# A change to a kernel

A Trainium2 kernel in raw Bass. Each change is traced through the code before it is run; then its result is given, and at the end why.

## The inputs

From the reference program:

~~~python
D_MODEL = 1024
BATCH = 1
SEQ = 512
DEPTH = 2
CHUNK = 64
N_MIXERS = 2
POOL_WINDOWS = (2, 4, 8, 16)
N_POOL_GROUPS = len(POOL_WINDOWS)
POOL_GROUP_DIM = D_MODEL // N_POOL_GROUPS
CONV_WIDTH = 3
D_FF = ((8 * D_MODEL // 3 + 255) // 256) * 256
N_SUB = 3
N_MOD = 3
RMS_EPS = 1e-6
N_POOL_LAYERS = (DEPTH + 1) // 2
N_CONV_LAYERS = DEPTH // 2
DEPTH_2 = 1
GRID_W = 64
CTX_LEN = 256
HEAD_DIM = 128
N_Q_HEADS = 8
N_KV_HEADS = 2
Q_PER_KV = N_Q_HEADS // N_KV_HEADS
Q_BLOCK = 128
ROPE_THETA = 10000.0
GLA_HEADS = 4
GLA_DK = D_MODEL // (2 * GLA_HEADS)
GLA_DV = D_MODEL // GLA_HEADS
GLA_GATE_RANK = 16
GLA_GATE_NORM = 16.0
GLA_CHUNK = 64
D_FF_2 = 4 * D_MODEL
EPS = 1e-6
IN_SIZES = (
    N_KV_HEADS * HEAD_DIM,
    N_KV_HEADS * HEAD_DIM,
    GLA_HEADS * GLA_DK,
    GLA_HEADS * GLA_DV,
    GLA_GATE_RANK,
    GLA_GATE_RANK,
    N_Q_HEADS * HEAD_DIM,
    GLA_HEADS * GLA_DK,
    GLA_HEADS * GLA_DV,
    D_MODEL,
    D_MODEL,
)
N_CTX_GROUPS = 6
def setup_inputs(seed=0):
    out = dict(first_inputs(seed))
    for name, value in second_inputs(seed + 1).items():
        if name != "x":
            out[name + "_2"] = value
    return out
def setup_inputs(seed=0):
    import zlib
    import numpy as np
    out = dict(_drawn_inputs(seed))
    spreads = {}
    factors = {'ctx_2': 3.956,
     'c_ctx_2': 3.236,
     'norm1_2': 8.0,
     'q_norm_2': 8.0,
     'k_norm_2': 8.0,
     'w_gk_fwd_2': 5.098,
     'b_gk_fwd_2': 22.434,
     'w_gk_bwd_2': 4.707,
     'b_gk_bwd_2': 21.472,
     'gla_norm_2': 23.188,
     'norm2_2': 16.267}
    for name, (base, spread) in spreads.items():
        noise = np.random.default_rng([zlib.crc32(name.encode()), seed]).standard_normal(out[name].shape)
        drawn = base * np.exp(spread * noise) if base else spread * noise
        out[name] = jnp.asarray(drawn.astype(out[name].dtype))
    for name, factor in factors.items():
        out[name] = (out[name] * factor).astype(out[name].dtype)
    return out
~~~

## The kernel

This version passes the check below. Parts that the changes do not touch are left out, as marked.

~~~python
from contextlib import ExitStack
import numpy as np
import concourse.bass as bass
from concourse import mybir
P = 128
D = 1024
KD = D // P
T = 512
TC = 256
TA = T + TC
F = 2816
FH = F // P // 2
# ... lines 13 to 15 left out
HD = 128
# ... lines 17 to 22 left out
CH = 128
# ... lines 24 to 32 left out
AX = mybir.AxisListType
# ... lines 34 to 50 stand in the diff
U_FFN = [0, FFN_UNITS + 1, 2 * FFN_UNITS + 1, 3 * FFN_UNITS + 1 + 16]
# ... lines 52 to 59 left out
U_MLP = U_WO + 4
N_UNITS = U_MLP + 32
# ... lines 62 to 70 left out
def host_tables():
    ident = np.eye(P, dtype=np.float32)
    half = HD // 2
    freqs = (10000.0 ** (-np.arange(0, half, 2, dtype=np.float32) / half)).astype(np.float32)
    t = np.arange(T)
    ang = np.stack([(t // GRID_W)[:, None].astype(np.float32) * freqs,
                    (t % GRID_W)[:, None].astype(np.float32) * freqs], axis=1)
    cos = np.zeros((HD, T), np.float32)
    sin = np.zeros((HD, T), np.float32)
    perm = np.zeros((HD, HD), np.float32)
    for d in range(HD):
        ax, ab, f = d // 64, (d // 32) % 2, d % 32
        cos[d] = np.cos(ang[:, ax, f])
        sin[d] = np.sin(ang[:, ax, f]) * (1 if ab else -1)
        perm[d, d ^ 32] = 1
    masks = np.zeros((P, len(LEVELS), P), np.int32)
    j, i = np.arange(P)[:, None], np.arange(P)[None, :]
    for n, s in enumerate(LEVELS):
        masks[:, n] = (j // (2 * s) == i // (2 * s)) & (j // s != i // s)
    keep = np.ones((P, T), np.float32)
    keep[:, ::CH] = 0
    pos = np.arange(16, dtype=np.float32) + 1
    edge = np.stack([np.where(pos < w, np.float32(w) / pos, 1) for w in POOL_WINDOWS])
    edge = np.broadcast_to(edge.astype(np.float32), (P, 4, 16))
    return {"t_ident": ident, "t_perm": perm, "t_cos": cos, "t_sin": sin, "t_masks": masks,
            "t_keep": keep, "t_edge": np.ascontiguousarray(edge)}
class At:
    def __init__(self, base, i=None, stride=0):
        self.base, self.i, self.stride = base, i, stride
# ... lines 100 to 106 left out
    def times(self, n):
        return At(self.base * n, self.i, self.stride * n)
    def half(self):
# ... lines 110 to 113 left out
def wait(eng, sem, at):
    assert at.base > 0 or at.i is None
    if at.base > 0:
        eng.wait_ge(sem, at.v)
def at(n):
    return At(n)
# ... lines 120 to 133 left out
def build(nc, ins, out):
    ctx_ = ExitStack()
    with ctx_:
        def sb(name, shape, dt=F32):
            return ctx_.enter_context(nc.sbuf_tensor(name, shape, dt))
        def psum(name, shape):
            return ctx_.enter_context(nc.psum_tensor(name, shape, F32))
        def sem(name):
            return ctx_.enter_context(nc.semaphore(name))
# ... lines 143 to 145 left out
        X = sb("x_res", [P, KD, T])
        H_HI = sb("h_hi", [P, KD, TA], F32R)
        H_LO = sb("h_lo", [P, KD, TA], F32R)
        IDENT = sb("ident", [P, P])
        ONES_D = sb("ones_d", [P, 2])
# ... lines 151 to 159 stand in the diff
        DIAG = sb("diag", [P, 4, P])
        SSQ = sb("ssq", [P, T])
        FLEX_KB = 86
        FLEX = sb("flex", [P, FLEX_KB * 256])
        FLEX0 = nc.sbuf_base - FLEX_KB * 1024
        def view(name, kb, shape, dt=F32):
# ... lines 166 to 179 stand in the diff
        EDGE = view("pool_edge", 24, [P, 4, 16])
        U_T = [view(f"conv_u{s}", 32 + 3 * s, [P, T + 2]) for s in range(2)]
        C_T = [view(f"conv_c{s}", 38 + 2 * s, [P, T]) for s in range(2)]
# ... lines 183 to 189 stand in the diff
        KEEP = view("keep", 19.5, [P, T])
# ... lines 191 to 234 left out
        STAT = sb("stat", [P, 64])
        PS = psum("ps", [P, 8 * T])
        BANK = [PS[:, b * T:(b + 1) * T] for b in range(8)]
# ... lines 238 to 242 left out
        evac_done = sem("evac_done")
        silu_made = sem("silu_made")
# ... lines 245 to 265 stand in the diff
        rt_made = sem("rt_made")
# ... lines 267 to 283 left out
        cv_3 = sem("cv_3")
# ... lines 285 to 291 stand in the diff
         o_rt, o_rs, o_diag, o_rb, o_xr, o_done, tab3_landed, k_raw, k_sq, k_ms, k_rt, k_rs, k_diag,
# ... lines 293 to 301 stand in the diff
            o_ms o_rt o_rs o_diag o_rb o_xr o_done tab3_landed k_raw k_sq k_ms k_rt k_rs
# ... lines 303 to 342 stand in the diff
                if len(src) == 2:
                    dst = dst.rearrange("p (k g m) -> p k g m", k=kt, g=2)
                    for g in range(2):
                        sp.dma_start(dst[:, :, g, :], src[g]).then_inc(landed[u.slot], 16)
# ... lines 347 to 350 left out
            def ffn(f):
# ... lines 352 to 354 left out
                for half in range(2):
# ... lines 356 to 360 left out
                    each(sp, IN_UNITS, 2, 1, in_unit)
                    def out_unit(m):
# ... lines 363 to 381 stand in the diff
            w_cout = ins["conv_w_out"][0].rearrange("(k p) m -> p k m", p=P)
            each(sp, 8, 0, 0, lambda j: unit(
# ... lines 384 to 386 left out
            each(sp, 4, 0, 2, lambda j: unit(
                j + (U_CONV + 12), KD, 2 * P, w_cout[:, :, bass.ds(j.times(2 * P).v, 2 * P)]))
            ffn(3)
# ... lines 390 to 396 stand in the diff
                for s in range(2):
# ... lines 398 to 401 left out
                    if s == 0:
                        sp.wait_ge(wgk_zero, 1)
# ... lines 404 to 417 left out
            with sp.Fori(1, KD + 1) as i:
                col = lambda c0: bass.ds(At(c0 - P, i, P).v, P)
# ... lines 420 to 425 left out
            def quarter(q):
                for j in range(4):
                    unit(q.times(8) + (U_MLP + j), KD, 2 * P, w_m1[:, :, bass.ds((q.times(D) + 2 * P * j).v, 2 * P)])
                for j in range(4):
                    unit(q.times(8) + (U_MLP + 4 + j), KD, 2 * P,
                         w_m2[:, bass.ds(q.times(KD).v, KD), 2 * P * j:2 * P * (j + 1)])
# ... lines 432 to 440 stand in the diff
            nc.gpsimd.memset(ONES[:], 1.0).then_inc(const_ready, 1)
            nc.gpsimd.memset(ONES_D[:, 0:1], 1.0 / D)
# ... lines 443 to 460 stand in the diff
# ... lines 461 to 463 left out
        def _(act):
            def split_hi(u):
                act.wait_ge(landed[u.slot], (u.half().times(32) + 32).v)
# ... lines 467 to 469 left out
            def squares(r, ready, tiles=range(KD)):
                for k in tiles:
                    ready(k)
                    wait(act, sq_summed, at(KD * r + k - 1))
                    nc.scalar.activation((SA if r == 7 else GT)[k % 2][:], X[:, k, :], ACT.Square).then_inc(sq_made, 1)
# ... lines 475 to 477 left out
            def h_hi(r, g):
                for k in range(KD):
# ... lines 480 to 482 left out
                    nc.scalar.activation(SA[k % 2][:], GT[k % 2][:], ACT.Identity,
                                         bias=MODS[:, 24 * g + k:24 * g + k + 1]).then_inc(h_made, 1)
# ... lines 485 to 488 left out
            def ffn(f):
                for half in range(2):
                    base = U_FFN[f] + half * (IN_UNITS + OUT_UNITS)
                    def in_unit(j):
# ... lines 493 to 496 left out
                        wait(act, evac_done, u - 1)
                        nc.scalar.activation(SA[u.slot][:], BANK[2 * u.slot][:], ACT.Silu).then_inc(silu_made, 1)
                    def out_unit(m):
                        split_hi(m + (base + IN_UNITS + 1))
                        if half and m.i is None and m.base >= OUT_UNITS - 2:
                            squares(FFN_NEXT[f], after_ffn(f), EARLY[m.base])
# ... lines 503 to 520 stand in the diff
                act.wait_ge(pool_mixed, k + 1)
                nc.scalar.copy(H_HI[:, k, 0:T], PH[:, k, :]).then_inc(p_hi_made, 1)
            squares(2, lambda k: act.wait_ge(pool_added, k // 2 + 1) if k < 6 else
# ... lines 524 to 545 left out
            squares(5, lambda k: act.wait_ge(evac_done, U_CONV + 12 + k // 2 + 1))
# ... lines 547 to 551 left out
# ... lines 552 to 562 stand in the diff
            nc.scalar.activation(STAT[:, 0:2], BANK[7][:, 0:2], ACT.Sqrt, bias=EPS_C[:]).then_inc(crt_made, 1)
            for k in range(KD):
                act.wait_ge(ch_made, k + 1)
                nc.scalar.copy(H_HI[:, k, T:TA], SG[k % 2][:, 0:TC]).then_inc(h_hi_made, 1)
# ... lines 567 to 573 left out
            with act.Fori(0, GH_ // 2) as i:
                for s in range(2):
                    hd, u = At(s, i, 2), At(U_G + 3 * s, i, 6)
# ... lines 577 to 583 stand in the diff
                        nc.scalar.activation(T2[:], T2[:], ACT.Exp).then_inc(z_exp, 1)
                        act.wait_ge(z_exp, zd.v)
                        nc.scalar.activation(T2[:], T2[:], ACT.Ln, bias=1.0).then_inc(z_ln, 1)
# ... lines 587 to 616 left out
            with act.Fori(0, NKV) as kv:
                for ui in range(2):
# ... lines 619 to 630 left out
                    for m in range(2):
                        a = At(2 * ui + m, kv, 4)
                        def exp_p(c):
                            act.wait_ge(nb_made, (a.times(4) + (c + 1)).v)
                            nc.scalar.activation(PP[c % 2][:], WIDE[4 + 2 * (c % 2)], ACT.Exp, bias=STAT[:, 34 + c % 2:35 + c % 2],
                                                 scale=STAT[:, 16 + 4 * m + c:17 + 4 * m + c],
                                                 accum_out=STAT[:, 36 + c % 2:37 + c % 2]).then_inc(p_exp, 1)
# ... lines 638 to 666 left out
            def quarter(q, last=False):
                for j in range(4):
# ... lines 669 to 672 left out
                    for m in range(2):
                        nc.scalar.activation(SA[m][:], BANK[2 * u.slot + m][:], ACT.Relu).then_inc(relu_made, 1)
# ... lines 675 to 677 left out
# ... lines 678 to 686 stand in the diff
                dve.wait_ge(hi_done, (u + 1).v)
# ... lines 688 to 727 stand in the diff
                    dve.wait_ge(sq_made, KD * r + k + 1)
                    if k == 0:
                        nc.vector.tensor_copy(SSQ[:], sq[0][:]).then_inc(sq_summed, 1)
                    else:
                        dve.wait_ge(sq_summed, KD * r + k)
                        nc.vector.tensor_tensor(SSQ[:], SSQ[:], sq[k % 2][:], ALU.add).then_inc(sq_summed, 1)
            def rstd_diag(r):
# ... lines 735 to 740 stand in the diff
                if k == 0:
                    dve.wait_ge(rb_made, r + 1)
                nc.vector.scalar_tensor_tensor(dst, X[:, k, :], gain, BANK[5][:], ALU.mult, ALU.mult).then_inc(xr_made, 1)
            def norm_split(r, g, ahead=None, tiles=range(KD)):
# ... lines 745 to 748 left out
                square_sums(r, tiles)
# ... lines 750 to 756 stand in the diff
# ... lines 757 to 762 left out
            def ffn(f):
                for half in range(2):
                    g = FFN_GROUPS[f][half]
                    base = U_FFN[f] + half * (IN_UNITS + OUT_UNITS)
                    q0 = (2 * f + half) * FH
                    def in_unit(j):
# ... lines 769 to 775 stand in the diff
                        dve.wait_ge(evac_done, (u + 1).v)
                        tile = lambda b: b[:, bass.ds(j.v, 1), :].rearrange("p a t -> p (a t)")
# ... lines 778 to 781 left out
# ... lines 782 to 805 stand in the diff
            norm_split(0, 0, None, ())
            ffn(0)
# ... lines 808 to 819 stand in the diff
                dve.wait_ge(h_made, KD + 2 * gi + 2)
                src, dst, s = h, PS_A, 1
                while s < w:
                    nc.vector.tensor_tensor(dst[:, :, s:T], src[:, :, s:T], src[:, :, 0:T - s], ALU.add)
                    nc.vector.tensor_copy(dst[:, :, 0:s], src[:, :, 0:s]).then_inc(pool_step, 1)
                    steps += 1
                    dve.wait_ge(pool_step, steps)
                    src, dst = dst, (PS_B if dst is PS_A else PS_A)
# ... lines 828 to 854 left out
            def cv_unit(j):
# ... lines 856 to 861 left out
# ... lines 862 to 868 stand in the diff
                dve.wait_ge(cv_2, (j + 1).v)
                nc.vector.scalar_tensor_tensor(cv, uu[:, 2:T + 2], tap(2), cv, ALU.mult, ALU.add).then_inc(cv_3, 1)
# ... lines 871 to 963 left out
            def states(hd, d, pb):
# ... lines 965 to 967 left out
                for n, c in enumerate(order):
                    if n == 0:
                        nc.vector.tensor_copy(ST[d][:, c, :], PS[:, pb * T + 3 * DV:pb * T + 4 * DV]).then_inc(st_made, 1)
                    else:
                        dve.wait_ge(st_made, (s0 + n).v)
                        before = order[n - 1]
                        col = before * CH + (CH - 1 if d == 0 else 0)
# ... lines 975 to 1047 left out
                        nc.vector.scalar_tensor_tensor(o, O_N[e], vec("gla_norm_2", e), SG[e][:], ALU.mult, ALU.mult).then_inc(o_done, 1)
# ... lines 1049 to 1069 left out
                nc.vector.scalar_tensor_tensor(K_X[:, h, 0:T], K_RAW[:, h, 0:T], vec("k_norm_2"), BANK[6 + h], ALU.mult, ALU.mult)
                nc.vector.scalar_tensor_tensor(KR[:, h, T:TA], K_RAW[:, h, T:TA], vec("k_norm_2"),
                                               BANK[0][:, TC * h:TC * (h + 1)], ALU.mult, ALU.mult).then_inc(k_x, 1)
# ... lines 1073 to 1084 left out
            with dve.Fori(0, NKV) as kv:
                for ui in range(2):
# ... lines 1087 to 1093 left out
                    nc.vector.tensor_scalar(QX[0][:], BANK[pb], vec("q_norm_2"), None, ALU.mult)
                    nc.vector.tensor_scalar(QX[1][:], BANK[pb + 1], vec("q_norm_2"), None, ALU.mult).then_inc(evac_done, 1)
# ... lines 1096 to 1111 left out
                    for m in range(2):
                        a = At(2 * ui + m, kv, 4)
                        def bias(c):
# ... lines 1115 to 1197 left out
        def _(pe):
            def products(u, kt, tiles, rhs_hi, rhs_lo, ready=None, banks=None, cols=T, bank_cols=0, first=True):
# ... lines 1200 to 1214 left out
                        last = pe.matmul(dst, lo[:, k, c], rhs_hi(k), start=False, stop=(k == kt - 1))
# ... lines 1216 to 1231 stand in the diff
                    last = pe.matmul(BANK[6][:, c:c + 1], SSQ[:, c * P:(c + 1) * P], ONES_D[:, 0:1], start=True, stop=True)
                last.then_inc(ms_made, 1)
                pe.wait_ge(diag_made, 4 * (r + 1))
# ... lines 1235 to 1241 stand in the diff
                    if half == 0:
                        pe.wait_ge(h_ready, H_BASE[FFN_NORM[f]] + 1)
                    def in_unit(j):
                        ready = None
                        if half == 0 and j.base == 0 :
                            ready = lambda k: pe.wait_ge(h_ready, H_BASE[FFN_NORM[f]] + k + 1)
                        products(j + base, KD, 2, h_part(H_HI), h_part(H_LO), ready).then_inc(pe_done, 1)
                    each(pe, IN_UNITS, 2, 1, in_unit)
# ... lines 1250 to 1273 stand in the diff
            pe.wait_ge(lo_done, U_POOL + 1)
# ... lines 1275 to 1302 left out
            norm(5)
# ... lines 1304 to 1314 stand in the diff
            last.then_inc(cms_made, 1)
            pe.wait_ge(cdiag_made, 2)
# ... lines 1317 to 1504 left out
            def quarter(q):
# ... lines 1506 to 1508 left out
                for j in range(4):
                    ready = (lambda k: pe.wait_ge(m_ready, (q.times(8) + (k + 1)).v)) if j == 0 else None
                    products(q.times(8) + (U_MLP + 4 + j), KD, 2, h_part(G_HI), h_part(G_LO), ready).then_inc(pe_done, 1)
# ... lines 1512 to 1538 stand in the diff
~~~

## The check

Each version is built for the chip and then run in the instruction-level simulator with its race detector on. The run must end, and the outputs must be finite and agree with the reference within bounds. A version can fail by a data race, a semaphore race, a deadlock, NaN or inf, wrong values, a read of memory that it has not written, or a refusal by the build. The simulator fills memory that was never written with NaN and refuses most reads of bytes that still belong to an earlier tile.

## Change 1, to the kernel above

~~~diff
--- before.py
+++ after.py
@@ -34,17 +34,16 @@
 IN_SIZES = (NKV * HD, NKV * HD, GH_ * DK, GH_ * DV, RANK, RANK, NQ * HD, GH_ * DK, GH_ * DV, D, D)
 (C_AK, C_AV, C_GK, C_GV, C_LR, _, C_AQ, C_GQ, C_GO, C_GA, C_GG) = (
     int(x) for x in np.cumsum((0,) + IN_SIZES)[:-1])
-VEC_ROWS = {}
+VEC_COLS = {}
 _at = 0
-for _name, _rows in (("c", 8), ("c_2", 8), ("c_ctx_2", 8), ("ada_b", 144), ("norm_g", 48),
-                     ("pool_scale", 8), ("conv_w", 24), ("final_g", 8), ("b_ada_2", 48),
-                     ("norm1_2", 8), ("norm2_2", 8), ("q_norm_2", 1), ("k_norm_2", 1),
+for _name, _cols in (("ada_b", 144), ("b_ada_2", 48), ("norm_g", 48), ("norm1_2", 8), ("norm2_2", 8),
+                     ("pool_scale", 8), ("conv_w", 24), ("final_g", 8), ("q_norm_2", 1), ("k_norm_2", 1),
                      ("b_gk_fwd_2", 4), ("b_gk_bwd_2", 4), ("gla_norm_2", 2)):
-    VEC_ROWS[_name] = (_at, _rows)
-    _at += _rows
+    VEC_COLS[_name] = (_at, _cols)
+    _at += _cols
 NVEC = _at
-NVT = -(-NVEC // P)
-N_VEC_DMAS = sum((a + n - 1) // P - a // P + 1 for a, n in VEC_ROWS.values())
+N_GROUPS = 8
+N_MODS = 24 * N_GROUPS
 IN_UNITS = FH
 OUT_UNITS = KD
 FFN_UNITS = 2 * (IN_UNITS + OUT_UNITS)
@@ -151,9 +150,9 @@
         ONES = sb("ones", [P, P])
         ONES_HD = sb("ones_hd", [P, 1])
         EPS_C = sb("eps_c", [P, 1])
-        VECS = sb("vecs", [P, NVT * P])
-        COND = sb("cond", [P, 24])
-        MODS = sb("mods", [P, 8 * 24 + 16])
+        VECS = sb("vecs", [P, NVEC])
+        MOD_SUMS = sb("mod_sums", [P, N_MODS + 16])
+        MODS = sb("mods", [P, N_MODS + 16])
         GAIN = sb("gain", [P, 9 * KD])
         GATE = sb("gate", [P, 8 * KD])
         RSTD4 = sb("rstd4", [P, 8])
@@ -166,14 +165,12 @@
             return nc.alloc_sbuf_tensor_at(name, shape, dt, offset=FLEX0 + int(kb * 1024))
         G_HI = view("g_hi", 0, [P, FH, T], F32R)
         G_LO = view("g_lo", 22, [P, FH, T], F32R)
-        ADA = [view(f"ada{h}", 44 + 6 * h, [P, 1536]) for h in range(2)]
-        ADA_FIRST = ADA + [view(f"ada_first{n}", 20 + 6 * n, [P, 1536]) for n in range(4)]
-        ACC = view("ada_acc", 56, [P, 3 * D])
+        ADA = [view("ada0", 44, [P, 1, D]), view("ada1", 48, [P, 2, D])]
+        ADA_FIRST = [view(f"ada_first{n}", 8 * n, [P, 2, D]) for n in range(7)] + [view("ada_first7", 76, [P, 2, D])]
+        CTX_W = [view(f"ada_ctx{n}", 76 + 4 * n, [P, D]) for n in range(2)]
+        COND = [view(f"cond{n}", 56 + 4 * n, [P, D]) for n in range(3)]
         SA = [view(f"silu_a{s}", 68 + 2 * s, [P, T]) for s in range(2)]
         GT = [view(f"g_t{s}", 72 + 2 * s, [P, T]) for s in range(2)]
-        ACC_C = view("ada_acc_ctx", 76, [P, 2 * D])
-        X_ROWS = view("x_rows", 0, [P, 4, D])
-        V_ROWS = view("vec_rows", 16, [P, NVT, P])
         PH = view("pool_h", 0, [P, KD, T])
         PS_A = view("pool_a", 16, [P, 2, T])
         PS_B = view("pool_b", 20, [P, 2, T])
@@ -183,7 +180,6 @@
         CV = view("conv_out", 16, [P, KD, T])
         Z_HI = view("z_hi", 0, [P, KD, T], F32R)
         Z_LO = view("z_lo", 16, [P, KD, T], F32R)
-        C_ROWS = view("ctx_rows", 0, [P, 2, D])
         C_X = view("ctx_t", 8, [P, KD, TC])
         O_T = view("gla_out", 0, [P, KD, T])
         MASKS = view("masks", 16, [P, len(LEVELS), P], I32)
@@ -245,21 +241,19 @@
         g_hi_made = sem("g_hi_made")
         g_ready = sem("g_ready")
         ada_landed = [sem(f"ada_landed{h}") for h in range(2)]
-        first_landed = [sem(f"ada_first_landed{n}") for n in range(6)]
+        first_landed = [sem(f"ada_first_landed{n}") for n in range(8)]
+        first_used = sem("ada_first_used")
         ada_used = [sem(f"ada_used{h}") for h in range(2)]
-        acc_cleared = sem("acc_cleared")
-        mod_summed = sem("mod_summed")
         mod_read = sem("mod_read")
         mod_done = sem("mod_done")
         const_ready = sem("const_ready")
-        in_landed = sem("in_landed")
+        in_landed = [sem(f"in_landed{n}") for n in range(4)]
         vec_landed = sem("vec_landed")
+        cond_landed = sem("cond_landed")
+        cond_2_landed = sem("cond_2_landed")
         tab_landed = sem("tab_landed")
-        vec_turned = sem("vec_turned")
-        vec_ready = sem("vec_ready")
+        edge_landed = sem("edge_landed")
         cond_ready = sem("cond_ready")
-        x_turned = sem("x_turned")
-        x_made = sem("x_made")
         sq_made = sem("sq_made")
         sq_summed = sem("sq_summed")
         ms_made = sem("ms_made")
@@ -285,7 +279,7 @@
         cz_made = sem("cz_made")
         z_hi_made = sem("z_hi_made")
         z_ready = sem("z_ready")
-        (c_landed, c_turned, c_made, csq_made, csq_summed, cms_made, crt_made, crs_made, cdiag_made,
+        (c_landed, csq_made, csq_summed, cms_made, crt_made, crs_made, cdiag_made,
          crb_made, cxr_made, ch_made, tab2_landed, wgk_zero, wgk_landed, z_made, z_out, z_min,
          z_exp, z_ln, g_made, b_made, kd_arg, kd_e, eb_made, kd_made, qb_made, kdt_t, kdt_made,
          sp_made, st_made, lv_d, lv_e, lv_k, lv_mm, lv_cp, dg_mm, dg_made, o_mm, o_cp, o_sq, o_ms,
@@ -293,9 +287,9 @@
          k_rb, k_x, k_rot, k_cos, k_sin, k_made, vs_made, q_sq, q_rot, q_rt, q_rs, q_sc, q_cos,
          q_sin, q_made, k_hi_made, k_ready, q_sum, q_hi_made, sc_made, mx_made, nb_made, p_exp,
          p_rr, p_norm, p_t, pt_made, pv_made, at_made, a_hi_made, a_ready, sig_made, y_a, y_g,
-         y_hi_made, y_ready, relu_made, m_hi_made, m_ready, row_t) = (
+         y_hi_made, y_ready, relu_made, m_hi_made, m_ready) = (
          sem(n) for n in """
-            c_landed c_turned c_made csq_made csq_summed cms_made crt_made crs_made
+            c_landed csq_made csq_summed cms_made crt_made crs_made
             cdiag_made crb_made cxr_made ch_made tab2_landed wgk_zero wgk_landed z_made
             z_out z_min z_exp z_ln g_made b_made kd_arg kd_e eb_made kd_made qb_made kdt_t
             kdt_made sp_made st_made lv_d lv_e lv_k lv_mm lv_cp dg_mm dg_made o_mm o_cp o_sq
@@ -303,40 +297,23 @@
             k_diag k_rb k_x k_rot k_cos k_sin k_made vs_made q_sq q_rot q_rt q_rs q_sc q_cos
             q_sin q_made k_hi_made k_ready q_sum q_hi_made sc_made mx_made nb_made p_exp
             p_rr p_norm p_t pt_made pv_made at_made a_hi_made a_ready sig_made y_a y_g
-            y_hi_made y_ready relu_made m_hi_made m_ready row_t
+            y_hi_made y_ready relu_made m_hi_made m_ready
             """.split())
-        out_made = sem("out_made")
         out_sem = sem("out_written")
         def vec(name, n=0):
-            return VECS[:, VEC_ROWS[name][0] + n:VEC_ROWS[name][0] + n + 1]
+            return VECS[:, VEC_COLS[name][0] + n:VEC_COLS[name][0] + n + 1]
         def vecs(name, a, b):
-            return VECS[:, VEC_ROWS[name][0] + a:VEC_ROWS[name][0] + b]
-        def ada_view(g):
-            w = ins["ada_w"][g // 3] if g < 6 else ins["w_ada_2"][0]
-            return w.rearrange("(k p) m -> p k m", p=P), 3 * D * (g % 3)
-        FFN_GROUPS = [(1, 2), (3, 4), (5, 6), (7, None)]
+            return VECS[:, VEC_COLS[name][0] + a:VEC_COLS[name][0] + b]
+        FFN_GROUPS = [(1, 2), (3, 4), (5, 6), (7, 8)]
         FFN_NORM = [0, 2, 3, 5]
         FFN_NEXT = [1, 3, 4, 6]
         EARLY = {OUT_UNITS - 2: range(5), OUT_UNITS - 1: (5, 6)}
         H_BASE = {0: 0, 2: 8, 3: 16, 4: 24, 5: 32, 7: 40, 8: 56}
-        MOD_READ = {g: g + 1 for g in range(6)} | {6: 8, 7: 9}
-        MOD_DONE = {g: 2 * g + 2 for g in range(6)} | {6: 15, 7: 17}
         block = ctx_.enter_context(nc.Block())
         @block.sync
         def _(sp):
-            sp.dma_start(X_ROWS[:], ins["x"][0].rearrange("(c p) d -> p c d", p=P)).then_inc(in_landed, 16)
-            for name, (row, rows) in VEC_ROWS.items():
-                flat = ins[name]
-                while len(flat.shape) > 1:
-                    flat = flat.rearrange("a b c -> (a b) c") if len(flat.shape) == 3 else flat.rearrange("a b -> (a b)")
-                src = flat.rearrange("(r q) -> r q", q=P)
-                done = 0
-                while done < rows:
-                    r = row + done
-                    n = min(rows - done, P - r % P)
-                    sp.dma_start(V_ROWS[r % P:r % P + n, r // P, :], src[done:done + n, :]).then_inc(vec_landed, 16)
-                    done += n
-            sp.dma_start(IDENT[:], ins["t_ident"]).then_inc(tab_landed, 16)
+            for n in range(4):
+                sp.dma_start(X[:, 2 * n:2 * n + 2, :], ins["x"][:, 2 * n:2 * n + 2, :]).then_inc(in_landed[n], 16)
             def unit(u, kt, width, *src):
                 wait(sp, lo_done, u - 1)
                 dst = W_RAW[u.slot][:, 0:kt * width * len(src)]
@@ -363,19 +340,15 @@
                         unit(m + (base + IN_UNITS), FH, P,
                              w_out[:, half * FH:(half + 1) * FH, bass.ds(m.times(P).v, P)])
                     each(sp, OUT_UNITS, 2, 2, out_unit)
-            w, _ = ada_view(0)
-            for n in range(2 * KD):
-                k, h = n // 2, n % 2
-                if n >= 6:
-                    sp.wait_ge(ada_used[h], k - 2)
-                sp.dma_start(ADA_FIRST[n % 6][:], w[:, k, 1536 * h:1536 * (h + 1)]).then_inc(first_landed[n % 6], 16)
+            for n in range(8):
+                sp.dma_start(ADA_FIRST[n][:], ins["ada_t"][:, 2 * n:2 * n + 2, :]).then_inc(first_landed[n], 16)
             w_in0 = ins["ffn_w_in"][0, 0].rearrange("(k p) (g m) -> p k g m", p=P, g=2)
             unit(at(0), KD, P, w_in0[:, :, 0, 0:P], w_in0[:, :, 1, 0:P])
             unit(at(1), KD, P, w_in0[:, :, 0, P:2 * P], w_in0[:, :, 1, P:2 * P])
             ffn(0)
             unit(at(U_POOL), KD, 2 * P, ins["pool_w"][0].rearrange("g (k p) m -> p (g k) m", p=P))
             sp.wait_ge(evac_done, U_POOL)
-            sp.dma_start(EDGE[:], ins["t_edge"]).then_inc(tab_landed, 16)
+            sp.dma_start(EDGE[:], ins["t_edge"]).then_inc(edge_landed, 16)
             ffn(1)
             ffn(2)
             w_cin = ins["conv_w_in"][0].rearrange("(k p) (g m) -> p k g m", p=P, g=3)
@@ -390,7 +363,7 @@
             w2 = ins["w_in_2"][0].rearrange("(k p) m -> p k m", p=P)
             unit(at(U_LR), KD, 2 * RANK, w2[:, :, C_LR:C_LR + 2 * RANK])
             sp.wait_ge(evac_done, U_LR)
-            sp.dma_start(C_ROWS[:], ins["ctx_2"][0].rearrange("(c p) d -> p c d", p=P)).then_inc(c_landed, 16)
+            sp.dma_start(C_X[:], ins["ctx_2"]).then_inc(c_landed, 16)
             sp.dma_start(MASKS[:], ins["t_masks"]).then_inc(tab2_landed, 16)
             sp.dma_start(KEEP[:], ins["t_keep"]).then_inc(tab2_landed, 16)
             with sp.Fori(1, GH_ // 2 + 1) as i:
@@ -432,9 +405,9 @@
             with sp.Fori(0, 3) as i:
                 quarter(At(0, i, 1))
             quarter(at(3))
-            for c in range(4):
-                sp.wait_ge(out_made, c + 1)
-                sp.dma_start(out[c * P:(c + 1) * P, :], X_ROWS[:, c, :]).then_inc(out_sem, 16)
+            for j in range(4):
+                sp.wait_ge(evac_done, N_UNITS - 3 + j)
+                sp.dma_start(out[:, 2 * j:2 * j + 2, :], X[:, 2 * j:2 * j + 2, :]).then_inc(out_sem, 16)
             sp.wait_ge(out_sem, 64)
         @block.gpsimd
         def _(pool):
@@ -443,18 +416,16 @@
             nc.gpsimd.memset(ONES_D[:, 1:2], 1.0 / DV)
             nc.gpsimd.memset(ONES_HD[:], 1.0 / HD).then_inc(const_ready, 1)
             nc.gpsimd.memset(EPS_C[:], EPS).then_inc(const_ready, 1)
-            nc.gpsimd.memset(ACC[:], 0.0).then_inc(acc_cleared, 1)
+            for n in range(2):
+                pool.dma_start(COND[n + 1][:], ins["conds"][n + 1:n + 2, :].broadcast_to([P, D])).then_inc(cond_2_landed, 16)
+            pool.wait_ge(first_used, 16)
             def ada(g, k):
-                w, col = ada_view(g)
-                for h in range(2):
-                    wait(pool, ada_used[h], k + 8 * g)
-                    pool.dma_start(ADA[h][:], w[:, bass.ds(k.v, 1), col + 1536 * h:col + 1536 * (h + 1)]
-                                   .rearrange("p a m -> p (a m)")).then_inc(ada_landed[h], 16)
-            for g in range(1, 8):
-                pool.wait_ge(mod_summed, g)
-                if g == 6:
-                    nc.gpsimd.memset(ACC_C[:], 0.0).then_inc(acc_cleared, 1)
-                nc.gpsimd.memset(ACC[:], 0.0).then_inc(acc_cleared, 1)
+                wait(pool, ada_used[0], k + 8 * (g - 1))
+                pool.dma_start(ADA[0][:], ins["ada_t"][:, bass.ds((k + (24 * g - 8)).v, 1), :]).then_inc(ada_landed[0], 16)
+                if g < N_GROUPS:
+                    wait(pool, ada_used[1], k + 8 * (g - 1))
+                    pool.dma_start(ADA[1][:], ins["ada_t"][:, bass.ds((k.times(2) + 24 * g).v, 2), :]).then_inc(ada_landed[1], 16)
+            for g in range(1, N_GROUPS + 1):
                 ada(g, at(0))
                 with pool.Fori(0, 7) as i:
                     ada(g, At(1, i, 1))
@@ -503,18 +474,21 @@
                     each(act, IN_UNITS, 2, 1, in_unit)
                     each(act, OUT_UNITS, 2, 2, out_unit)
                 squares(FFN_NEXT[f], after_ffn(f), (KD - 1,))
-            act.wait_ge(vec_ready, 1)
-            nc.scalar.activation(COND[:], VECS[:, 0:24], ACT.Silu).then_inc(cond_ready, 1)
-            for k in range(KD):
-                act.wait_ge(x_turned, k + 1)
-                nc.scalar.copy(X[:, k, :], BANK[k % 4][:]).then_inc(x_made, 1)
+            act.dma_start(COND[0][:], ins["conds"][0:1, :].broadcast_to([P, D])).then_inc(cond_landed, 16)
+            act.dma_start(IDENT[:], ins["t_ident"]).then_inc(tab_landed, 16)
+            act.dma_start(VECS[:], ins["vecs"]).then_inc(vec_landed, 16)
+            act.wait_ge(cond_landed, 16)
+            nc.scalar.activation(COND[0][:], COND[0][:], ACT.Silu).then_inc(cond_ready, 1)
             act.wait_ge(const_ready, 3)
-            squares(0, lambda k: act.wait_ge(x_made, k + 1))
+            squares(0, lambda k: act.wait_ge(in_landed[k // 2], 16))
             split_hi(at(0))
             split_hi(at(1))
             root(0)
             h_hi(0, 0)
             ffn(0)
+            act.wait_ge(cond_2_landed, 32)
+            for n in range(2):
+                nc.scalar.activation(COND[n + 1][:], COND[n + 1][:], ACT.Silu).then_inc(cond_ready, 1)
             split_hi(at(U_POOL + 1))
             root(1)
             for k in range(KD):
@@ -552,11 +526,8 @@
             squares(7, lambda k: act.wait_ge(xr_made, KD * 6 + k + 1))
             root(7)
             h_hi(7, 6)
+            act.wait_ge(c_landed, 16)
             for k in range(KD):
-                act.wait_ge(c_turned, 2 * (k // 2) + 2)
-                nc.scalar.copy(C_X[:, k, :], BANK[k // 2][:, TC * (k % 2):TC * (k % 2 + 1)]).then_inc(c_made, 1)
-            for k in range(KD):
-                act.wait_ge(c_made, k + 1)
                 wait(act, csq_summed, at(k - 1))
                 nc.scalar.activation(SG[k % 2][:, 0:TC], C_X[:, k, :], ACT.Square).then_inc(csq_made, 1)
             act.wait_ge(cms_made, 1)
@@ -577,7 +548,7 @@
                     split_hi(u + 1)
                     for d in range(2):
                         zd = hd.times(2) + (d + 1)
-                        bias = VECS[:, bass.ds((hd + VEC_ROWS[("b_gk_fwd_2", "b_gk_bwd_2")[d]][0]).v, 1)]
+                        bias = VECS[:, bass.ds((hd + VEC_COLS[("b_gk_fwd_2", "b_gk_bwd_2")[d]][0]).v, 1)]
                         act.wait_ge(z_made, zd.v)
                         nc.scalar.activation(T1[:], WIDE[6], ACT.Identity, bias=bias).then_inc(z_out, 1)
                         act.wait_ge(z_min, zd.v)
@@ -678,9 +649,6 @@
             with act.Fori(0, 3) as i:
                 quarter(At(0, i, 1))
             quarter(at(3), True)
-            for c in range(4):
-                act.wait_ge(row_t, c + 1)
-                nc.scalar.copy(X_ROWS[:, c, :], PS[:, 2 * T * (c % 2):2 * T * (c % 2 + 1)]).then_inc(out_made, 1)
         @block.vector
         def _(dve):
             def split_lo(u):
@@ -688,40 +656,51 @@
                 n = unit_size(u.base)
                 nc.vector.tensor_tensor(W_LO[u.slot][:, 0:n], W_RAW[u.slot][:, 0:n],
                                         W_HI[u.slot][:, 0:n].bitcast(F32), ALU.subtract).then_inc(lo_done, 1)
+            def mod_column(tile, cond, n):
+                return nc.vector.scalar_tensor_tensor(tile, tile, 1.0, COND[cond][:], ALU.mult, ALU.mult,
+                                                      accum_out=MOD_SUMS[:, bass.ds(n.v, 1)])
             def ada(g, k):
-                for h in range(2):
-                    dve.wait_ge(ada_landed[h], ((k + (8 * g - 7)).times(16)).v)
-                    if h == 0 and k.base == 0:
-                        dve.wait_ge(acc_cleared, g + 1 + (g >= 6))
-                    wait(dve, ada_used[h], k + 8 * g)
-                    acc = ACC[:, 1536 * h:1536 * (h + 1)]
-                    cond = 0 if g < 6 else 8
+                dve.wait_ge(ada_landed[0], (k + (8 * g - 7)).times(16).v)
+                mod_column(ADA[0][:, 0, :], 0 if g < 7 else 1, k + (24 * g - 8)).then_inc(ada_used[0], 1)
+                if g == N_GROUPS:
+                    return
+                dve.wait_ge(ada_landed[1], (k + (8 * g - 7)).times(16).v)
+                for a in range(2):
+                    n = k.times(2) + (24 * g + a)
                     if g == 6:
-                        n = 1536 if h == 0 else 512
-                        acc_c = ACC_C[:, 1536 * h:1536 * h + n]
-                        nc.vector.scalar_tensor_tensor(acc_c, ADA[h][:, 0:n], COND[:, bass.ds((k + 16).v, 1)],
-                                                       acc_c, ALU.mult, ALU.add)
-                    nc.vector.scalar_tensor_tensor(acc, ADA[h][:], COND[:, bass.ds((k + cond).v, 1)],
-                                                   acc, ALU.mult, ALU.add).then_inc(ada_used[h], 1)
+                        nc.vector.scalar_tensor_tensor(CTX_W[a][:], ADA[1][:, a, :], 1.0, COND[2][:], ALU.mult, ALU.mult,
+                                                       accum_out=MOD_SUMS[:, bass.ds((k.times(2) + (N_MODS + a)).v, 1)])
+                    last = mod_column(ADA[1][:, a, :], 0 if g < 6 else 1, n)
+                last.then_inc(ada_used[1], 1)
             def modulation(g):
-                bias = vecs("ada_b", 24 * g, 24 * g + 24) if g < 6 else vecs("b_ada_2", 24 * (g - 6), 24 * (g - 6) + 24)
-                gain = vecs("norm_g", 8 * g, 8 * g + 8) if g < 6 else vecs(("norm1_2", "norm2_2")[g - 6], 0, 8)
-                dve.wait_ge(mod_summed, g + 1)
-                m = MODS[:, 24 * g:24 * g + 24]
-                nc.vector.tensor_tensor(m, BANK[7][:, 0:24], bias, ALU.add).then_inc(mod_read, 1)
+                a, b = (24 * g - 8 if g else 0), (24 * g + 16 if g < N_GROUPS else N_MODS)
+                if g == 0:
+                    dve.wait_ge(first_used, 16)
+                    dve.wait_ge(vec_landed, 16)
+                else:
+                    dve.wait_ge(ada_used[0], 8 * g)
+                    dve.wait_ge(ada_used[1], 8 * min(g, N_GROUPS - 1))
+                add = nc.vector.tensor_tensor(MODS[:, a:b], MOD_SUMS[:, a:b], VECS[:, a:b], ALU.add)
                 if g == 6:
-                    nc.vector.tensor_tensor(MODS[:, 192:208], BANK[7][:, 24:40], bias[:, 0:16], ALU.add).then_inc(mod_read, 1)
-                dve.wait_ge(mod_read, MOD_READ[g])
-                nc.vector.scalar_tensor_tensor(GAIN[:, 8 * g:8 * g + 8], m[:, 8:16], 1.0, gain, ALU.add, ALU.mult).then_inc(mod_done, 1)
-                gate = GATE[:, 8 * g:8 * g + 8]
-                if g in FFN_NORM:
-                    nc.vector.tensor_scalar(gate, m[:, 16:24], 0.5, None, ALU.mult).then_inc(mod_done, 1)
-                elif g == 1:
-                    nc.vector.tensor_tensor(gate, m[:, 16:24], vecs("pool_scale", 0, 8), ALU.mult).then_inc(mod_done, 1)
-                else:
-                    nc.vector.tensor_copy(gate, m[:, 16:24]).then_inc(mod_done, 1)
-                if g == 6:
-                    nc.vector.scalar_tensor_tensor(GAIN[:, 64:72], MODS[:, 200:208], 1.0, gain, ALU.add, ALU.mult).then_inc(mod_done, 1)
+                    add = nc.vector.tensor_tensor(MODS[:, N_MODS:N_MODS + 16], MOD_SUMS[:, N_MODS:N_MODS + 16],
+                                                  VECS[:, 24 * g:24 * g + 16], ALU.add)
+                add.then_inc(mod_read, 1)
+                dve.wait_ge(mod_read, g + 1)
+                if g > 0:
+                    gate, m = GATE[:, 8 * g - 8:8 * g], MODS[:, 24 * g - 8:24 * g]
+                    if g - 1 in FFN_NORM:
+                        last = nc.vector.tensor_scalar(gate, m, 0.5, None, ALU.mult)
+                    elif g - 1 == 1:
+                        last = nc.vector.tensor_tensor(gate, m, vecs("pool_scale", 0, 8), ALU.mult)
+                    else:
+                        last = nc.vector.tensor_copy(gate, m)
+                if g < N_GROUPS:
+                    gain = vecs("norm_g", 8 * g, 8 * g + 8) if g < 6 else vecs(("norm1_2", "norm2_2")[g - 6], 0, 8)
+                    last = nc.vector.scalar_tensor_tensor(GAIN[:, 8 * g:8 * g + 8], MODS[:, 24 * g + 8:24 * g + 16], 1.0,
+                                                          gain, ALU.add, ALU.mult)
+                    if g == 6:
+                        last = nc.vector.scalar_tensor_tensor(GAIN[:, 64:72], MODS[:, N_MODS + 8:N_MODS + 16], 1.0, gain, ALU.add, ALU.mult)
+                last.then_inc(mod_done, 1)
             def square_sums(r, tiles=range(KD)):
                 sq = SA if r == 7 else GT
                 for k in tiles:
@@ -735,6 +714,8 @@
                 dve.wait_ge(rt_made, r + 1)
                 nc.vector.reciprocal(RSTD4[:, 0:4], RSTD4[:, 4:8]).then_inc(rs_made, 1)
                 dve.wait_ge(rs_made, r + 1)
+                if r == 0:
+                    dve.wait_ge(tab_landed, 16)
                 for c in range(4):
                     nc.vector.tensor_scalar(DIAG[:, c, :], IDENT[:], RSTD4[:, c:c + 1], None, ALU.mult).then_inc(diag_made, 1)
             def normed(r, k, dst, gain):
@@ -750,7 +731,7 @@
                 if ahead is not None:
                     split_lo(at(ahead))
                 rstd_diag(r)
-                dve.wait_ge(mod_done, MOD_DONE[g])
+                dve.wait_ge(mod_done, g + 1)
                 for k in range(KD):
                     normed(r, k, GT[k % 2][:], GAIN[:, 8 * g + k:8 * g + k + 1])
                     if k >= 1:
@@ -769,7 +750,7 @@
                         u, q = j + base, j + q0
                         if half or j.i is not None or j.base:
                             split_lo(u + 1)
-                        if g is not None and j.i is not None:
+                        if j.i is not None:
                             ada(g, j - 2)
                         dve.wait_ge(silu_made, (q + 1).v)
                         nc.vector.tensor_tensor(GT[u.slot][:], SA[u.slot][:], BANK[2 * u.slot + 1][:], ALU.mult).then_inc(evac_done, 1)
@@ -782,24 +763,22 @@
                     def out_unit(m):
                         u = m + (base + IN_UNITS)
                         split_lo(u + 1)
+                        if m.i is None and m.base == 0:
+                            modulation(g)
                         if half and m.i is None and m.base >= OUT_UNITS - 2:
                             square_sums(FFN_NEXT[f], EARLY[m.base])
                         dve.wait_ge(pe_done, (u + 1).v)
+                        if m.i is None and m.base == 0:
+                            dve.wait_ge(mod_done, g + 1)
                         add_branch(m, BANK[2 * u.slot], FFN_NORM[f]).then_inc(evac_done, 1)
-                        if g is not None and m.i is None and m.base == 1:
-                            modulation(g)
                     each(dve, OUT_UNITS, 2, 2, out_unit)
-            dve.wait_ge(vec_turned, 1)
-            nc.vector.tensor_copy(VECS[:, 0:NVEC], BANK[6][:, 0:NVEC]).then_inc(vec_ready, 1)
-            square_sums(0)
             dve.wait_ge(cond_ready, 1)
-            dve.wait_ge(acc_cleared, 1)
-            for n in range(2 * KD):
-                k, h = n // 2, n % 2
-                dve.wait_ge(first_landed[n % 6], 16 * (n // 6 + 1))
-                wait(dve, ada_used[h], at(k))
-                acc = ACC[:, 1536 * h:1536 * (h + 1)]
-                nc.vector.scalar_tensor_tensor(acc, ADA_FIRST[n % 6][:], COND[:, k:k + 1], acc, ALU.mult, ALU.add).then_inc(ada_used[h], 1)
+            for n in range(16):
+                if n % 2 == 0:
+                    dve.wait_ge(first_landed[n // 2], 16)
+                mod_column(ADA_FIRST[n // 2][:, n % 2, :], 0, at(n)).then_inc(first_used, 1)
+                if n % 2:
+                    square_sums(0, (n // 2,))
             split_lo(at(0))
             split_lo(at(1))
             modulation(0)
@@ -808,12 +787,12 @@
             square_sums(1, (KD - 1,))
             split_lo(at(U_POOL + 1))
             rstd_diag(1)
-            dve.wait_ge(mod_done, MOD_DONE[1])
+            dve.wait_ge(mod_done, 2)
             for k in range(KD):
                 normed(1, k, PH[:, k, :], GAIN[:, 8 + k:9 + k])
                 dve.wait_ge(xr_made, KD + k + 1)
                 nc.vector.tensor_scalar(PH[:, k, :], PH[:, k, :], MODS[:, 24 + k:25 + k], None, ALU.add).then_inc(h_made, 1)
-            dve.wait_ge(tab_landed, 32)
+            dve.wait_ge(edge_landed, 16)
             steps = 0
             for gi, w in enumerate(POOL_WINDOWS):
                 h = PH[:, 2 * gi:2 * gi + 2, :]
@@ -862,7 +841,7 @@
                 nc.vector.tensor_tensor(uu[:, 2:T + 2], C_T[u.slot][:], BANK[2 * u.slot + 1][:], ALU.mult).then_inc(evac_done, 1)
                 dve.wait_ge(evac_done, (u + 1).v)
                 cv = CV[:, bass.ds(j.v, 1), :].rearrange("p a t -> p (a t)")
-                tap = lambda n: VECS[:, bass.ds((j + (VEC_ROWS["conv_w"][0] + 8 * n)).v, 1)]
+                tap = lambda n: VECS[:, bass.ds((j + (VEC_COLS["conv_w"][0] + 8 * n)).v, 1)]
                 nc.vector.tensor_scalar(cv, uu[:, 0:T], tap(0), None, ALU.mult).then_inc(cv_1, 1)
                 dve.wait_ge(cv_1, (j + 1).v)
                 nc.vector.scalar_tensor_tensor(cv, uu[:, 1:T + 1], tap(1), cv, ALU.mult, ALU.add).then_inc(cv_2, 1)
@@ -1216,16 +1195,6 @@
                 return last
             def h_part(b, a=0, n=T):
                 return lambda k: b[:, k, a:a + n]
-            def mod_sums(g):
-                for h in range(2):
-                    pe.wait_ge(ada_used[h], 8 * g + 8)
-                wait(pe, mod_read, at(MOD_READ.get(g - 1, 0)))
-                for t in range(24):
-                    last = pe.matmul(BANK[7][:, t:t + 1], ACC[:, t * P:(t + 1) * P], ONES[:, 0:1], start=True, stop=True)
-                if g == 6:
-                    for t in range(16):
-                        last = pe.matmul(BANK[7][:, 24 + t:25 + t], ACC_C[:, t * P:(t + 1) * P], ONES[:, 0:1], start=True, stop=True)
-                last.then_inc(mod_summed, 1)
             def norm(r):
                 pe.wait_ge(sq_summed, KD * (r + 1))
                 for c in range(4):
@@ -1235,7 +1204,6 @@
                 pe.matmul(BANK[5][:], ONES[:], DIAG[:].rearrange("p c t -> p (c t)"), start=True, stop=True).then_inc(rb_made, 1)
             def ffn(f):
                 for half in range(2):
-                    g = FFN_GROUPS[f][half]
                     base = U_FFN[f] + half * (IN_UNITS + OUT_UNITS)
                     q0 = (2 * f + half) * FH
                     pe.wait_ge(lo_done, base + 1)
@@ -1250,24 +1218,8 @@
                     def out_unit(m):
                         ready = (lambda k: pe.wait_ge(g_ready, q0 + k + 1)) if m.base == 0 else None
                         products(m + (base + IN_UNITS), FH, 1, h_part(G_HI), h_part(G_LO), ready).then_inc(pe_done, 1)
-                        if g is not None and m.i is None and m.base == 1:
-                            mod_sums(g)
                     each(pe, OUT_UNITS, 2, 2, out_unit)
-            pe.wait_ge(tab_landed, 16)
-            pe.wait_ge(vec_landed, 16 * N_VEC_DMAS)
-            for t in range(NVT):
-                n = min(P, NVEC - t * P)
-                last = pe.transpose(BANK[6][:, t * P:t * P + n], V_ROWS[0:n, t, :], IDENT[0:n, 0:n])
-            last.then_inc(vec_turned, 1)
-            pe.wait_ge(in_landed, 16)
-            for k in range(KD):
-                wait(pe, x_made, at(k - 3))
-                for c in range(4):
-                    last = pe.transpose(BANK[k % 4][:, c * P:(c + 1) * P], X_ROWS[:, c, k * P:(k + 1) * P], IDENT[:])
-                last.then_inc(x_turned, 1)
             pe.wait_ge(const_ready, 3)
-            pe.wait_ge(vec_ready, 1)
-            mod_sums(0)
             norm(0)
             ffn(0)
             norm(1)
@@ -1304,11 +1256,6 @@
             ffn(3)
             norm(6)
             norm(7)
-            pe.wait_ge(c_landed, 16)
-            for k in range(KD):
-                for c in range(2):
-                    last = pe.transpose(BANK[k // 2][:, TC * (k % 2) + c * P:TC * (k % 2) + (c + 1) * P], C_ROWS[:, c, k * P:(k + 1) * P], IDENT[:])
-                last.then_inc(c_turned, 1)
             pe.wait_ge(csq_summed, KD)
             for c in range(2):
                 last = pe.matmul(BANK[7][:, c:c + 1], SSQ[:, c * P:(c + 1) * P], ONES_D[:, 0:1], start=True, stop=True)
@@ -1512,27 +1459,28 @@
             with pe.Fori(0, 3) as i:
                 quarter(At(0, i, 1))
             quarter(at(3))
-            pe.wait_ge(evac_done, N_UNITS)
-            for c in range(4):
-                wait(pe, out_made, at(c - 1))
-                for f in range(KD):
-                    last = pe.transpose(PS[:, 2 * T * (c % 2) + f * P:2 * T * (c % 2) + (f + 1) * P], X[:, f, c * P:(c + 1) * P], IDENT[:])
-                last.then_inc(row_t, 1)
-INPUTS = ("x", "c", "ada_w", "ada_b", "norm_g", "ffn_w_in", "ffn_w_out", "pool_w", "pool_scale",
-          "conv_w_in", "conv_w", "conv_w_out", "final_g", "c_2", "ctx_2", "c_ctx_2", "w_ada_2",
-          "b_ada_2", "norm1_2", "w_in_2", "q_norm_2", "k_norm_2", "w_gk_fwd_2", "b_gk_fwd_2",
-          "w_gk_bwd_2", "b_gk_bwd_2", "gla_norm_2", "w_br_attn_2", "w_br_gla_2", "w_out_2",
-          "norm2_2", "w_mlp1_2", "w_mlp2_2")
+INPUTS = ("ffn_w_in", "ffn_w_out", "pool_w", "conv_w_in", "conv_w_out", "w_in_2", "w_gk_fwd_2", "w_gk_bwd_2",
+          "w_br_attn_2", "w_br_gla_2", "w_out_2", "w_mlp1_2", "w_mlp2_2")
+def columns(a):
+    return np.asarray(a).reshape(-1, P).T
+def feature_tiles(rows):
+    return np.asarray(rows)[0].T.reshape(KD, P, -1).transpose(1, 0, 2)
+def layouts(inputs):
+    ada = [np.asarray(inputs["ada_w"])[n] for n in range(2)] + [np.asarray(inputs["w_ada_2"])[0]]
+    return {"x": feature_tiles(inputs["x"]), "ctx_2": feature_tiles(inputs["ctx_2"]),
+            "vecs": np.concatenate([columns(inputs[n]) for n in VEC_COLS], axis=1),
+            "conds": np.stack([np.asarray(inputs[n]).reshape(-1) for n in ("c", "c_2", "c_ctx_2")]),
+            "ada_t": np.concatenate([a.T.reshape(-1, P, D) for a in ada]).transpose(1, 0, 2)}
 def kernel(**inputs):
     from concourse import bacc
     from concourse.bass_utils import run_bass_kernel_spmd
     nc = bacc.Bacc("TRN2", target_bir_lowering=False, num_devices=1)
     arrays, args = {}, {}
-    for name, a in list((n, inputs[n]) for n in INPUTS) + list(host_tables().items()):
+    for name, a in list((n, inputs[n]) for n in INPUTS) + list(layouts(inputs).items()) + list(host_tables().items()):
         a = np.ascontiguousarray(a)
         arrays[f"in_{name}"] = a
         args[name] = nc.dram_tensor(f"in_{name}", a.shape, mybir.dt.from_np(a.dtype), kind="ExternalInput").ap()
-    out = nc.dram_tensor("out_0", (1, T, D), F32, kind="ExternalOutput").ap()
-    build(nc, args, out[0])
+    out = nc.dram_tensor("out_0", (P, KD, T), F32, kind="ExternalOutput").ap()
+    build(nc, args, out)
     got = run_bass_kernel_spmd(nc, [arrays], core_ids=[0])
-    return got.results[0]["out_0"]
+    return np.ascontiguousarray(np.asarray(got.results[0]["out_0"]).transpose(1, 0, 2).reshape(1, D, T).transpose(0, 2, 1))
~~~

### Trace

1. Hunks in order.
 - Vector table: VEC_ROWS becomes VEC_COLS, reordered; NVEC changes.
 - SBUF: VECS shrinks, MOD_SUMS is added, COND moves into FLEX.
 - FLEX views: ADA, ADA_FIRST, CTX_W and COND replace ACC, ACC_C, X_ROWS, V_ROWS and C_ROWS.
 - Semaphores: first_used, in_landed[4], cond_landed, cond_2_landed and edge_landed arrive; ten go.
 - SP: X, ADA_FIRST, C_X and the output move without on-chip transposes.
 - Pool: COND[1..2] loads, and a new ada stream for g = 1..8.
 - ACT: issues the COND[0], IDENT and VECS loads; Silu on COND; row copies removed.
 - DVE: modulation sums become scalar_tensor_tensor with accum_out; modulation(g) is reshaped.
 - PE: mod_sums and all input/output transposes removed.
 - Host: layouts() and a transposed output.

2. Table: 144+48+48+8+8+8+24+8+1+1+4+4+2 = 308 columns, with ada_b at 0..143 and b_ada_2 at 144..191. So `VECS[:, a:b]` lines up with modulation columns 0..191. VECS+COND was 384+24 words and VECS+MOD_SUMS is 308+208, so growth is 432 bytes per partition. The SBUF total is not printed, but the growth is small.

3. FLEX map in KB: ADA_FIRST[0..6] 0-56, ADA_FIRST[7] 76-84, COND 56-68, SA 68-72, GT 72-76, ADA0 44-48, ADA1 48-56, CTX_W 76-84, all within 86. Do the first loads meet the norm-0 squares? Those use GT at 72-76, which is disjoint. COND sits where ACC was, live until g=8 in ffn(3) instead of g=7; the printed conv views end at 42, and pool, G and Z views lie below 44.

4. ADA0/ADA1 overlay ADA_FIRST[5] and [6]. Can Pool overwrite them early? `pool.wait_ge(first_used, 16)` stands before the first ada, and DVE increments first_used once for each of 16 columns. G_HI and G_LO are first written inside ffn(0), after DVE has passed those columns, since g data comes from its evac_done. Closed.

5. Pool/DVE handshake. g=1, k=0: no used wait; the DMA raises ada_landed[0] to 16, and DVE waits (0+1)*16 = 16. k=1: Pool waits used 1, DVE waits 32. g=4, k=3: Pool waits 27, DVE waits 28*16 = 448. g=8, k=7: Pool waits 63, DVE waits 1024. For ADA1 the last is g=7, k=7, and both sides omit g=8. DVE calls ada with j-2 for loop trips j=2..9, giving k=0..7. One DMA per semaphore is in flight, so partial increments of two DMAs cannot mix.

6. Columns. ADA0 brings 24g-8+k, the previous group's gate; ADA1 brings 24g+2k and +1, shift and scale. At g=8 the last is 184+7 = 191, the end of 72+72+48 = 192 tiles. Conditions: gate uses c until g=6 (group 5) and c_2 from g=7; shift/scale switches at g=6; context goes to 192..207 with COND[2]. `a.T.reshape(-1, P, D)` gives [tile, p, d], matching the sum over d. Correct.

7. At g=6 the context instruction reads `ADA[1][:, a, :]`, then mod_column overwrites it in place. The later instruction shares the DVE queue, and no wait stands between the two; the hazard is write-after-read, not a read of a new result. Next k is gated by ada_landed[1], which follows ada_used[1]. CTX_W is separate from ADA1. Both tensor inputs start at partition 0, so the quadrant hang described for VectorE has no trigger.

8. Are sums visible when read? modulation(g) waits ada_used[0] at 8g and ada_used[1] at 8*min(g,7), or first_used 16 and vec_landed 16 for g=0. Then mod_read g+1 precedes the GATE/GAIN reads of MODS. Explicit same-engine waits cover the read-after-writes. That accum_out is a fresh sum over the free dimension is not settled by a printed line; it is the intended meaning of the operand.

9. Gates come one group late; is one used before it exists? ffn(0), half 0: modulation(1) makes gate 0 at m=0, then `dve.wait_ge(mod_done, g + 1)` before add_branch. ffn(1) half 0 makes gate 2; gate 3 comes from modulation(4) in ffn(1), before ffn(2); gate 5 from modulation(6) in ffn(2). Pool's gate 1 comes from ffn(0) half 1, conv's gate 4 from ffn(2) half 0, gates 6 and 7 from ffn(3). mod_done rises once per call, so norm waits at g+1 suit: norm 1 waits 2, group 7 waits 8.

10. COND[1] and [2]: ACT waits cond_2_landed 32, both DMAs complete. DVE never waits cond_ready 3. Suspicion: a race at g=6? ACT runs both Silus before root(1), and `dve.wait_ge(rt_made, r + 1)` in rstd_diag(1) follows ACT's FIFO past them, long before g=6. Closed through rt_made.

11. Start-up cycle? ACT needs cond_landed, then in_landed and const_ready; squares k waits sq_summed k-1. DVE needs cond_ready 1, first_landed, then sq_made. No instruction in that ring waits for a later one. SP reaches the ADA_FIRST loads without waits.

12. Removed waits. PE lost tab_landed, vec_landed and in_landed. IDENT now reaches DVE through `dve.wait_ge(tab_landed, 16)` at r=0, and PE through diag_made. X reaches DVE through sq_made behind in_landed. ACT's VECS reads follow DVE's vec_landed through xr_made. EDGE has edge_landed. PE no longer writes banks before norm(0), so the lost x_made guards protected nothing now present.

13. C_X now receives a DMA at 8-16 after `sp.wait_ge(evac_done, U_LR)`. MASKS begins at 16 and KEEP at 19.5, so the loads are disjoint. By then every ffn(3) unit is evacuated, and G_HI's matmul reads precede evac_done. ACT waits c_landed 16 before squares. SG's placement is left out; ACT reaches those writes only after h_hi(7,6), which follows PE's norm(7) through xr_made. The removed transposes also take away banks 0..3 traffic there.

14. Output. Slice j holds tiles 2j and 2j+1, made by unit N_UNITS-4+j, and SP waits N_UNITS-3+j: 61st-style count, the unit plus one. The DVE lines of the last quarter are left out; the old code read all X after evac_done N_UNITS, consistent with this per-unit increment. out_sem ends at 64. Host `transpose(1, 0, 2).reshape(1, D, T).transpose(0, 2, 1)` restores rows.

15. No printed line yields a fault. The riskiest new access is the DVE read of COND[1]/COND[2] with no direct wait, closed by rt_made; next is the late gate, closed by the mod_done wait. Residual doubt sits in accum_out and the left-out last-quarter evacuations. Forecast: the version should pass.

Verdict before the run: it passes the check (chance of passing: 77 in 100).

### Result

The version passed the check. It also gave the right result on a Trainium2 chip.

## Why change 1 passed

A near version failed with a data race:

~~~text
RaceCondition: Single-core race (core 0)
WRITE(ada_ctx_61) without proper synchronization with prior op WRITE(ada_ctx_61) which is DVE instruction #634, but this WRITE is only synchronized with DVE instructions through #630.
Prior Instruction I-4962 : DVE TensorScalarPtr out=[dt.float32@ada_ctx_61_set:[[1024, 128], [1, 1024]], dt.float32@mod_sums_set:R[DVE_tmp_4960][[208, 128], [1, 1]]] in=[dt.float32@ada1_52_set:[[2048, 128], [1, 1024]], 1, dt.float32@cond2_64_set:[[1024, 128], [1, 1024]]] op0=AluOpType.mult reverse0=False op1=AluOpType.mult reverse1=False apply_transpose=False is_tensor_scalar_addr=False is_scalar_tensor_tensor=True is_tensor_tensor_scan=False negate_second_output=False 
[cut]
~~~

From that version to this one:

~~~diff
--- before.py
+++ after.py
@@ -168,5 +168,5 @@
         ADA = [view("ada0", 44, [P, 1, D]), view("ada1", 48, [P, 2, D])]
         ADA_FIRST = [view(f"ada_first{n}", 8 * n, [P, 2, D]) for n in range(7)] + [view("ada_first7", 76, [P, 2, D])]
-        CTX_W = view("ada_ctx", 76, [P, D])
+        CTX_W = [view(f"ada_ctx{n}", 76 + 4 * n, [P, D]) for n in range(2)]
         COND = [view(f"cond{n}", 56 + 4 * n, [P, D]) for n in range(3)]
         SA = [view(f"silu_a{s}", 68 + 2 * s, [P, T]) for s in range(2)]
@@ -669,5 +669,5 @@
                     n = k.times(2) + (24 * g + a)
                     if g == 6:
-                        nc.vector.scalar_tensor_tensor(CTX_W[:], ADA[1][:, a, :], 1.0, COND[2][:], ALU.mult, ALU.mult,
+                        nc.vector.scalar_tensor_tensor(CTX_W[a][:], ADA[1][:, a, :], 1.0, COND[2][:], ALU.mult, ALU.mult,
                                                        accum_out=MOD_SUMS[:, bass.ds((k.times(2) + (N_MODS + a)).v, 1)])
                     last = mod_column(ADA[1][:, a, :], 0 if g < 6 else 1, n)
~~~

The easiest place to break is the discarded product of the context sums. At `g == 6` each trip of `ada` runs two `scalar_tensor_tensor` instructions, `a` = 0 and 1, whose wanted result is only `accum_out`. Their full products go to `CTX_W[a][:]`, views at 76 and 80 KB, so the two writes in a trip share no bytes, and no wait stands between them.

Across trips the same tile is rewritten, but a chain orders that. `last.then_inc(ada_used[1], 1)` ends the trip, Pool waits `ada_used[1]` before the next `ADA[1]` load, and DVE waits `ada_landed[1]`. At k = 1 Pool waits 41 and DVE waits 42*16 = 672.

The near version had one `CTX_W` tile. Its message names a write to `ada_ctx_61` at DVE #634, while the later write is synchronized only through #630. The second instruction is cut from the message, so the pair is likely `a` = 0 then `a` = 1 of one trip. The deciding rule comes from the message: two DVE writes to the same bytes need a synchronization, and queue order does not count. The other products overwrite their own slices, `ADA[1][:, a, :]`, which differ by `a`. The near version on a chip: not run; this version also gave the right result on the chip.

The trace in hindsight. The forecast was right. Steps 5 and 7 decided most: the used/landed handshake and "Next k is gated by ada_landed[1], which follows ada_used[1]". 

The gap is in step 7. It checks the in-place overwrite and the next trip, but not the two `CTX_W` writes inside one trip, which the near version shows to be the real risk. Step 15 ranks the `COND` read as riskiest instead.

Step 8's doubt about `accum_out` and step 14's left-out last-quarter lines are settled by the result. Step 13 also rested on an unprinted `SG` placement, and step 2 on an SBUF total that is not printed.

To carry over. When a reduction's full output is thrown away into a scratch tile, check each pair of same-engine writes to that tile, within a trip as well as across trips, for a wait or for separate bytes.
